# A change to a kernel

A Trainium2 kernel in raw Bass. Each change is traced through the code before it is run; then its result is given, and at the end why.

## The inputs

From the reference program:

~~~python
D_MODEL = 1024
BATCH = 1
SEQ = 256
DEPTH = 2
HEAD_DIM = 64
ROT_DIM = HEAD_DIM // 4
ROPE_THETA = 500000.0
NORM_EPS = 1e-6
NEG_INF = -1e30
MOBA_HEADS = 8
MOBA_BLOCK = 256
MOBA_TOPK = 3
MOBA_Q_CHUNK = 32
NSA_HEADS = 8
NSA_KV_HEADS = 2
NSA_GROUP = NSA_HEADS // NSA_KV_HEADS
NSA_CMP_LEN = 32
NSA_CMP_STRIDE = 16
NSA_CMP_HIDDEN = 256
NSA_SEL_BLOCK = 64
NSA_SEL_TOPK = 16
NSA_WINDOW = 512
NSA_Q_CHUNK = 32
NSA_FORCE = 1e4
DIFF_HEADS = 8
DIFF_QK_DIM = HEAD_DIM
DIFF_V_DIM = 2 * HEAD_DIM
DIFF_Q_CHUNK = 128
FFN_HIDDEN = -(-8 * D_MODEL // (3 * 256)) * 256
MOBA_W = MOBA_HEADS * HEAD_DIM
NSA_Q_W = NSA_HEADS * HEAD_DIM
NSA_KV_W = 3 * 2 * NSA_KV_HEADS * HEAD_DIM
NSA_GATE_W = 3 * NSA_HEADS
SPARSE_IN = 3 * MOBA_W + NSA_Q_W + NSA_KV_W + NSA_GATE_W
SPARSE_SPLITS = [MOBA_W, 2 * MOBA_W, 3 * MOBA_W, 3 * MOBA_W + NSA_Q_W, 3 * MOBA_W + NSA_Q_W + NSA_KV_W]
SPARSE_OUT = MOBA_W + NSA_Q_W
DIFF_OUT = DIFF_HEADS * DIFF_V_DIM
GRID_W = 64
CTX_LEN = 256
def setup_inputs(seed=0):
    out = dict(first_inputs(seed))
    for name, value in second_inputs(seed + 1).items():
        if name != "x":
            out[name + "_2"] = value
    return out
def setup_inputs(seed=0):
    import zlib
    import numpy as np
    out = dict(_drawn_inputs(seed))
    spreads = {}
    factors = {'attn_norm': 4.057,
     'moba_q_norm': 8.0,
     'moba_k_norm': 8.0,
     'nsa_q_norm': 8.0,
     'nsa_k_norm': 8.0,
     'nsa_cmp_pos': 7.296,
     'diff_q_norm': 8.0,
     'diff_k_norm': 8.0,
     'diff_out_norm': 5.885,
     'ctx_2': 4.216,
     'norm_g_2': 4.592,
     'pool_scale_2': 8.0,
     'attn_q_g_2': 28.529,
     'attn_k_g_2': 27.093,
     'final_g_2': 8.243}
    for name, (base, spread) in spreads.items():
        noise = np.random.default_rng([zlib.crc32(name.encode()), seed]).standard_normal(out[name].shape)
        drawn = base * np.exp(spread * noise) if base else spread * noise
        out[name] = __import__('jax').numpy.asarray(drawn.astype(out[name].dtype))
    for name, factor in factors.items():
        out[name] = (out[name] * factor).astype(out[name].dtype)
    return out
~~~

## The kernel

This version passes the check below. Parts that the changes do not touch are left out, as marked.

~~~python
from contextlib import ExitStack
import numpy as np
import concourse.bass as bass
from concourse import mybir
F32 = mybir.dt.float32
F32R = mybir.dt.float32r
BF16 = mybir.dt.bfloat16
I32 = mybir.dt.int32
ALU = mybir.AluOpType
ACT = mybir.ActivationFunctionType
AX = mybir.AxisListType.X
P = 128
D = 1024
S = 256
TT = S // P
# ... lines 16 to 18 left out
HD = 64
# ... lines 20 to 22 left out
EPS = 1e-6
# ... lines 24 to 30 left out
CONST_COLS = {}
# ... lines 32 to 34 left out
    CONST_COLS[_name] = (_at, _at + _n)
    _at += _n
NCONST = _at
# ... lines 38 to 81 left out
def build(nc, x, c, positions, ada_w, ada_b, attn_norm, ffn_norm, ffn_w_gate, ffn_w_up, ffn_w_down,
# ... lines 83 to 88 left out
    with stack:
        def sb(name, shape, dt=F32):
            return stack.enter_context(nc.sbuf_tensor(name, shape, dt))
        sems = {}
        def sem(name):
            if name not in sems:
                sems[name] = stack.enter_context(nc.semaphore(name))
            return sems[name]
# ... lines 97 to 101 left out
        work = sb("work", [P, 16384])
# ... lines 103 to 107 left out
        cst = sb("cst", [P, NCONST])
# ... lines 109 to 115 left out
        gains = sb("gains", [P, 8, HD])
        gains2 = sb("gains2", [P, 2, HD2])
# ... lines 118 to 122 left out
        lam_p = sb("lam_p", [P, 4, HD])
        lam_s = sb("lam_s", [P, 8])
        mark = sb("mark", [P, 4])
        stat = sb("stat", [P, 64])
        rstat = sb("rstat", [P, 64])
# ... lines 128 to 132 left out
        hbuf = sb("hbuf", [P, 2, 512])
        rowsum = sb("rowsum", [P, 48])
        rowmax = sb("rowmax", [P, 2, 4])
# ... lines 136 to 143 left out
        def const(name):
            a, b = CONST_COLS[name]
            return cst[:, a:b]
        def wk(a, n):
            return work[:, a:a + n]
# ... lines 149 to 164 left out
        KC, KS, KW, VC, MV, VS, VW, NG = 1536, 1664, 1792, 1920, 2048, 2560, 2688, 2816
# ... lines 166 to 168 left out
        kvl = wk(2048, 2048).rearrange("p (t n) -> p t n", t=TT)
        q3 = wk(4096, 2048).rearrange("p (t n) -> p t n", t=TT)
# ... lines 171 to 175 left out
        def seg(name, kind, srcs, count, width=1024):
# ... lines 177 to 181 left out
        for n, parts in enumerate(SP_PARTS):
# ... lines 183 to 206 left out
        def unit_parts(s_, i, dst):
# ... lines 208 to 211 left out
            if kind in ("row", "down"):
                parts, col = [], 0
# ... lines 214 to 232 left out
        tile0_done, quarter_done = sem("tile0_done"), sem("quarter_done")
# ... lines 234 to 240 left out
        def end_of(name):
            return by_name[name]["base"] + by_name[name]["count"] - 1
# ... lines 243 to 273 left out
        for _ in range(8):
# ... lines 275 to 284 left out
        for _ in range(4):
# ... lines 286 to 294 left out
        for _ in range(12):
# ... lines 296 to 326 left out
        act_emptied, dve_emptied = sem("act_emptied"), sem("dve_emptied")
        act_count, dve_count = [0], [0]
# ... lines 329 to 363 left out
        SPARSE_TURNS = [(0, 0, "act"), (2, 1, "dve"), (4, 3, "act"), (6, 0, "dve"),
                        (14, 4, "blocks"), (16, 5, "blocks"), (12, 3, "act"), (8, 6, "dve"), (10, 2, "act")]
        TURNED_BY = {e: [g for g, s_ in enumerate(SPARSE_TURNS) if s_[2] == e] for e in ("act", "dve")}
# ... lines 367 to 374 left out
        def att(stage):
            a = Att()
            a.n = stage
            a.scores, a.negmax, a.exps = sem(f"a{stage}_scores"), sem(f"a{stage}_negmax"), sem(f"a{stage}_exps")
# ... lines 379 to 381 left out
            a.width = 512 if stage == 3 else 384
            a.maps = 1 if stage == 1 else 2
            a.lag = 1 if stage == 3 else 2
            a.scaled = sem(f"a{stage}_scaled")
            base = {0: 12288, 1: 10240, 3: 10240}[stage]
            a.depth = 3 if stage == 0 else 2
            a.p = wk(base, 2 * a.depth * a.width).rearrange("p (b m n) -> p b m n", b=a.depth, m=2)
            base += 2 * a.depth * a.width
            if stage == 1:
                a.mix = wk(base, 2 * a.width).rearrange("p (b m n) -> p b m n", b=2, m=1)
                base += 2 * a.width
            a.pt = wk(base, 2 * a.maps * a.width).rearrange("p (b m n) -> p b m n", b=2, m=a.maps)
            a.scale = float(HD2 if stage == 3 else HD) ** -0.5
# ... lines 395 to 400 stand in the diff
            if layer == 0:
                if n == 0:
                    views = [r0[:, t, 0:1024].rearrange("p (a b d) -> p a b d", a=2, b=8) for t in range(TT)]
                else:
                    views = [r0[:, t, 1024:VC].rearrange("p (a b d) -> p a b d", a=1, b=14) for t in range(TT)]
                return views, HD, [wk(7728 + 1024 * t, 1024) for t in range(TT)], gains[:, 0:2, :] if n == 0 else None, n
            if layer == 1:
                views = [r1[:, t, 1024 * n:1024 * n + 1024].rearrange("p (a b d) -> p a b d", a=1, b=16) for t in range(TT)]
                return views, HD, [wk(6144 + 2048 * t, 1024) for t in range(TT)], gains[:, 6 + n:7 + n, :], 5 + n
            rows, gn, nh = ((kvc, 1, 4), (q3, 0, 8), (kvl, 1, 4))[n]
            views = [rows[:, t, 0:nh * P].rearrange("p (a b d) -> p a b d", a=1, b=nh) for t in range(TT)]
            return views, HD2, [wk(6144 + 1024 * t, 1024) for t in range(TT)], gains2[:, gn:gn + 1, :], 14 + n
        def squares_of(views, sq):
            a, b, d = views[0].shape[1:4]
            return [q[:, 0:a * b * d].rearrange("p (a b d) -> p a b d", a=a, b=b) for q in sq]
        block = stack.enter_context(nc.Block())
        @block.sync
        def _(sp):
            ld = sem("small_params")
            sp.dma_start(cst[:, :], consts).then_inc(ld, 16)
# ... lines 421 to 450 left out
            def small_loads():
                g = sem("gains_landed")
                rows = [moba_q_norm[0:1], moba_k_norm[0:1], nsa_q_norm[0:1], nsa_k_norm[0, 0:1], nsa_k_norm[0, 1:2],
                        nsa_k_norm[0, 2:3], diff_q_norm[0:1], diff_k_norm[0:1]]
                for n, row in enumerate(rows):
                    sp.dma_start(gains[:, n, :], row.to_broadcast([P, HD])).then_inc(g, 16)
                sp.dma_start(gains2[:, 0, :], attn_q_g_2[0:1].to_broadcast([P, HD2])).then_inc(g, 16)
                sp.dma_start(gains2[:, 1, :], attn_k_g_2[0:1].to_broadcast([P, HD2])).then_inc(g, 16)
                sp.dma_start(gain_o[:, :], diff_out_norm[0:1].to_broadcast([P, HD2])).then_inc(g, 16)
                for n in range(4):
                    sp.dma_start(lam_p[:, n, :], diff_lambda[0, n:n + 1].to_broadcast([P, HD])).then_inc(g, 16)
# ... lines 462 to 475 left out
            sp.dma_start(final_g, final_g_2.rearrange("(a n) -> a n", a=1).to_broadcast([P, D])).then_inc(sem("final_landed"), 16)
# ... lines 477 to 483 left out
        def _(act):
# ... lines 485 to 490 left out
            def link(ins):
                chained[0] += 1
                ins.then_inc(chain, 1)
                act.wait_ge(chain, chained[0])
            def split_half(u, h):
                s_ = seg_of(u)
                w = unit_width(s_)
                part = slice(h * w // 2, (h + 1) * w // 2)
                nc.scalar.activation(whi[:, u % SPLIT_SLOTS, part], raw_view("w", u)[:, part], ACT.Copy).then_inc(hi_ready, 1)
            def split_to(last):
                while split_next[0] <= min(last, UNITS - 1):
                    u = split_next[0]
                    split_next[0] += 1
                    raw_wait(act, "w", u)
                    if u >= SPLIT_SLOTS:
                        act.wait_ge(unit_done, u - SPLIT_SLOTS + 1)
                    for h in range(2):
                        split_half(u, h)
# ... lines 509 to 515 left out
            def hidden_out(s_, i):
                u = s_["base"] + i
                tag = s_["name"][2:]
                if s_["kind"] == "pair":
# ... lines 520 to 524 left out
                    nc.scalar.activation(hbuf[:, n % 2, :], ps[:, H_BANKS[i % 4], :], ACT.Silu).then_inc(hact_done, 1)
                else:
# ... lines 527 to 529 left out
                    nc.scalar.activation(hbuf[:, b, :], ps[:, H_BANKS[i % 4], :], ACT.Relu).then_inc(hact_done, 1)
                    act.wait_ge(hact_done, hid_base[tag] + i + 1)
                    at = 512 * i
                    nc.scalar.activation(hid[:, at:at + 512], hbuf[:, b, :], ACT.Square).then_inc(hid_done, 1)
# ... lines 534 to 551 left out
            def square_heads(layer, n):
                views, _, sq, _, panel = heads_of(layer, n)
                act.wait_ge(act_emptied, act_count[panel + 1])
                act.wait_ge(dve_emptied, dve_count[panel + 1])
                for v, q in zip(views, squares_of(views, sq)):
                    nc.scalar.activation(q, v, ACT.Square).then_inc(head_squares, 1)
            def row_segment(name, hold=2, heads=None, hooks=None):
                s_ = by_name[name]
                last = end_of(name)
                split_to(s_["base"] + 2)
                for i in range(s_["count"] - 1):
                    split_to(min(s_["base"] + i + 3, last + hold))
                    if i == 0 and heads is not None:
                        square_heads(*heads)
                    if hooks is not None and i in hooks:
                        hooks[i]()
            def sparse_turn(g):
                r, bank, _ = SPARSE_TURNS[g]
                act.wait_ge(sem("turned0"), g + 1)
                nc.scalar.activation(qt0[:, r:r + 2, :].rearrange("p a b -> p (a b)"), ps[:, bank, :], ACT.Copy).then_inc(sem("turn_act0"), 1)
            def panel_rows(rows, col, width):
                act.wait_ge(tile0_done, ROW_PANELS.index(panel_no[0]) + 1)
                for h in range(2):
                    w = min(512, width - 512 * h)
                    nc.scalar.activation(rows[:, 0, col + 512 * h:col + 512 * h + w], ps[:, D_BANKS[h], 0:w], ACT.Copy).then_inc(act_emptied, 1)
            def next_panel():
                panel_no[0] += 1
            def norm_rows():
# ... lines 580 to 588 left out
                def square(t, h):
                    if n > 0:
                        act.wait_ge(sem("res_ready"), 4 * RESIDUALS_BEFORE[n] - 3 + 2 * t + h)
                    nc.scalar.activation(junk[:, 2 * t + h, :], res[:, strm, t, 512 * h:512 * h + 512], ACT.Square, scale=1.0 / 32.0,
                                         accum_out=sums[:, n % 2, t, h:h + 1]).then_inc(sem("squares"), 1)
# ... lines 594 to 603 left out
                if n < len(NORMS):
                    act.wait_ge(sem("rstd0"), n + 1)
                    for h in range(2):
                        cols = slice(512 * h, 512 * h + 512)
                        nc.scalar.activation(xn[:, 0, cols], res[:, strm, 0, cols], ACT.Identity, bias=0.0, scale=rstat[:, 0:1]).then_inc(sem("xn_ready0"), 1)
# ... lines 609 to 625 left out
            def gate():
                e = gate_no[0]
                gate_no[0] += 1
                if e > 0:
                    act.wait_ge(dve_emptied, dve_count[res_panels[e - 1] + 1])
# ... lines 631 to 639 left out
            def sparse_attention():
                a = ATT[0]
                def exps(i):
                    act.wait_ge(a.negmax, i + 1)
                    if i >= a.depth:
                        act.wait_ge(a.turned, i - a.depth + 1)
                    for m in range(2):
                        for lo, hi, r in ((0, 128, 0), (128, 384, 1)):
                            ins = nc.scalar.activation(a.p[:, i % a.depth, m, lo:hi], ps[:, 2 * (i % 2) + m, lo:hi], ACT.Exp, scale=a.scale,
                                                       bias=rowmax[:, i % 2, 2 * m + r:2 * m + r + 1],
                                                       accum_out=rowsum[:, 4 * i + 2 * m + r:4 * i + 2 * m + r + 1])
                    ins.then_inc(a.exps, 1)
                def copy_pt(i):
# ... lines 653 to 655 left out
                    nc.scalar.activation(a.pt[:, i % 2, :, :], ps[:, 4:6, 0:a.width], ACT.Copy).then_inc(a.pT, 1)
# ... lines 657 to 659 left out
                for i in range(a.steps + a.lag + 1):
                    if i < a.steps:
                        exps(i)
                    if i == 2:
                        act.wait_ge(extra_used, 4 * CMP_AFTER + 4)
                        nc.scalar.activation(hide, ps[0:64, 6, 256:512], ACT.Exp, scale=-1.0).then_inc(sem("cmp_exp1"), 1)
                    if i == 6:
                        act.wait_ge(sem("cmp_shift"), 1)
                        nc.scalar.activation(cmp_s, cmp_s, ACT.Exp, scale=float(HD) ** -0.5).then_inc(sem("cmp_exp"), 1)
# ... lines 669 to 672 left out
                    if i in (8, 9):
                        split_to(end_of("in0_2") + i - 7)
            def attention(stage):
                a = ATT[stage]
                def exps(i):
                    act.wait_ge(a.negmax, i + 1)
                    if i >= 2:
                        if stage == 1:
                            act.wait_ge(a.mixed, i - 1)
                        else:
                            act.wait_ge(a.turned, i - 1)
                    for m in range(2):
                        bank = 2 * (i % 2) + m
                        if stage == 3:
                            spans = ((0, 512, 0),)
                        else:
                            spans = ((0, 128, 0), (128, 384, 1))
# ... lines 690 to 697 stand in the diff
                    if i >= 2:
                        act.wait_ge(a.pv, i - 1)
                    if stage == 1:
                        src = ps[:, 4 + i % 2, 0:a.width]
                        dst = a.pt[:, i % 2, 0, :]
                    else:
                        src = ps[:, 4:6, 0:a.width]
                        dst = a.pt[:, i % 2, :, :]
                    nc.scalar.activation(dst, src, ACT.Copy).then_inc(a.pT, 1)
                for i in range(a.steps + a.lag + 1):
                    if i < a.steps:
# ... lines 709 to 716 left out
            for n, (blk, col) in enumerate(((0, 96), (1, 104), (1, 112))):
                ins = nc.scalar.activation(cpad[:, blk, :, n // 2:n // 2 + 1], paramT[:, col:col + 8].rearrange("p (k a) -> p k a", a=1), ACT.Silu)
# ... lines 719 to 724 left out
            split_to(0)
# ... lines 726 to 729 left out
            for n, w in enumerate((1024, 1024, 792)):
                row_segment(f"in0_{n}", hold=0 if n == 2 else 2, heads=(0, n - 1) if n else None,
                            hooks={1: gate, 2: early_turns} if n == 2 else None)
                panel_rows(r0, 1024 * n, w)
                next_panel()
                if n < 2:
                    split_to(end_of(f"in0_{n}") + 3)
            for g in TURNED_BY["act"][2:]:
                sparse_turn(g)
            act.wait_ge(dve_emptied, 6)
            act.wait_ge(act_emptied, 6)
            nc.scalar.activation(gsig[:, :, :], r0[:, :, NG:SP_IN], ACT.Exp, scale=-1.0).then_inc(sem("gsig_exp"), 1)
            sparse_attention()
            row_segment("out0", hold=1)
            next_panel()
            norm(end_of("out0") + 3)
            stream("up0")
            stream("down0", hold_last=True)
            next_panel()
            norm(end_of("down0") + 3)
            for n in range(3):
                row_segment(f"in1_{n}", heads=(1, n - 1) if n else None)
                panel_rows(r1, 1024 * n, 1024)
# ... lines 753 to 760 stand in the diff
            out_turn(1)
            row_segment("out1", hold=1)
            next_panel()
            norm(end_of("out1") + 3)
            stream("up1")
            stream("down1", hold_last=True)
            next_panel()
            for s_ in range(2):
                norm(end_of("down1" if s_ == 0 else "down20") + 3)
                gate_no[0] += 1
                next_panel()
                norm(end_of(f"pool{s_}") + 3)
# ... lines 773 to 775 left out
            norm(end_of("down21") + 3)
            row_segment("kvc")
            panel_rows(kvc, 0, 1024)
            next_panel()
            norm(end_of("kvc") + 3)
            for n, (name, rows) in enumerate((("q3", q3), ("kvl", kvl))):
                row_segment(name, heads=(3, n))
                panel_rows(rows, 0, 1024)
                next_panel()
                if name == "kvl":
                    square_heads(3, 2)
                if name == "q3":
                    split_to(end_of(name) + 3)
# ... lines 789 to 800 left out
        def _(pool):
# ... lines 802 to 813 left out
            def pool_loads(name):
                lo_wait(pool, by_name[name]["base"] + by_name[name]["count"] - 1, 1)
                pool.dma_start(wk(0, 2048), pool_mats).then_inc(sem("pool_landed"), 16)
                pool.dma_start(wk(2048, D), pool_scale_2[0:1].to_broadcast([P, D])).then_inc(sem("pool_landed"), 16)
# ... lines 818 to 826 left out
        def _(dve):
# ... lines 828 to 841 left out
            def link(ins):
                need(put(ins))
            def vector_out(n=1):
                for _ in range(n):
                    g = vector_no[0]
                    vector_no[0] += 1
                    dve.wait_ge(extra_used, EXTRA.index(("ada", g, 3)) + 1)
                    dve.wait_ge(bias_landed[g % MOD_SLOTS], bias_count(g))
                    m = modrow[:, g % MOD_SLOTS, :]
                    nc.vector.tensor_tensor(m, ps[:, ADA_BANK, 0:256], m, ALU.add).then_inc(mod_rows, 1)
# ... lines 852 to 865 left out
            def split_to(last):
                while split_next[0] <= min(last, UNITS - 1):
                    u = split_next[0]
                    split_next[0] += 1
                    w = unit_width(seg_of(u))
                    for h in range(2):
                        part = slice(h * w // 2, (h + 1) * w // 2)
                        dve.wait_ge(hi_ready, 2 * u + h + 1)
                        nc.vector.tensor_tensor(wlo[:, u % SPLIT_SLOTS, part], raw_view("w", u)[:, part], whi[:, u % SPLIT_SLOTS, part].bitcast(F32),
                                                ALU.subtract).then_inc(lo_ready, 1)
            def split_hidden(s_, i):
                d = down_index(s_["base"] + i)
                dve.wait_ge(act_hi_ready, d + 1)
                nc.vector.tensor_tensor(act_lo[:, d % 2, :], hid[:, 512 * i:512 * i + 512], act_hi[:, d % 2, :].bitcast(F32), ALU.subtract).then_inc(act_lo_ready, 1)
            def hidden_out(s_, i):
# ... lines 881 to 888 left out
                nc.vector.tensor_tensor(hid[:, at:at + 512], ps[:, H_BANKS[i % 4], :], hbuf[:, n % 2, :], ALU.mult).then_inc(hid_done, 1)
# ... lines 890 to 907 left out
            def row_segment(name, hold=2, heads=None):
                s_ = by_name[name]
                last = end_of(name)
                split_to(s_["base"] + 2)
                for i in range(s_["count"]):
                    if i < s_["count"] - 1:
                        split_to(min(s_["base"] + i + 3, last + hold))
                    if heads is not None:
                        heads(i)
            def panel_rows(rows, col, width):
                dve.wait_ge(unit_done, panel_end[panel_no[0]])
                panel_no[0] += 1
                for h in range(2):
                    w = min(512, width - 512 * h)
                    nc.vector.tensor_copy(rows[:, 1, col + 512 * h:col + 512 * h + w], ps[:, D_BANKS[2 + h], 0:w]).then_inc(dve_emptied, 1)
            def half_sum(t):
# ... lines 924 to 926 left out
                nc.vector.tensor_scalar(root[:, 2 + t:3 + t], sums[:, n % 2, t, 0:1], EPS, None, ALU.add).then_inc(sem("half_sum"), 1)
            def residual(strm, follow=True):
# ... lines 929 to 941 left out
                for t in range(TT):
                    for h in range(2):
# ... lines 944 to 950 left out
                        nc.vector.tensor_tensor(tmp[:, t, cols], ps[:, D_BANKS[q], :], gate_b[:, cols], ALU.mult).then_inc(dve_emptied, 1)
                        dve.wait_ge(dve_emptied, dve_count[n] + q + 1)
                        nc.vector.tensor_tensor(res[:, strm, t, cols], res[:, strm, t, cols], tmp[:, t, cols], ALU.add).then_inc(sem("res_ready"), 1)
                dve.wait_ge(sem("res_ready"), 4 * gate_no[0])
            def rsqrt(n):
                x, y, z = stat[:, 0:n], rstat[:, 0:n], nwt[:, 0:n]
                link(nc.vector.tensor_scalar(nwt_i[:, 0:n], stat[:, 0:n].bitcast(I32), 1, None, ALU.logical_shift_right))
                link(nc.vector.tensor_scalar(rstat[:, 0:n].bitcast(I32), nwt_i[:, 0:n], -1.0, float(0x5F3759DF), ALU.mult, ALU.add))
                nc.vector.tensor_scalar(x, x, -0.5, None, ALU.mult)
                for _ in range(3):
                    link(nc.vector.tensor_tensor(z, y, y, ALU.mult))
                    link(nc.vector.tensor_tensor(z, z, x, ALU.mult))
                    link(nc.vector.scalar_tensor_tensor(out=y, in0=z, scalar=1.5, in1=y, op0=ALU.add, op1=ALU.mult))
# ... lines 964 to 994 left out
            def norm_columns():
                n = norm_no[0] - 1
                strm, l, f = NORMS[n]
                if n in PLAIN:
                    s_ = (n - 4) // 2
                    dve.wait_ge(sem("pool_landed"), 32 * (s_ + 1))
                    for h in range(2):
                        dve.wait_ge(gate_psum, 2 * (4 + 2 * s_) + h + 1)
                        nc.vector.tensor_tensor(gate_b[:, 512 * h:512 * h + 512], ps[:, D_BANKS[h], :], wk(2048 + 512 * h, 512), ALU.mult).then_inc(sem("pool_gate"), 1)
# ... lines 1004 to 1008 left out
                def low(ks):
                    assert ks.stop - ks.start <= 2
                    nc.vector.tensor_tensor(hT_lo[:, ks, :], full[:, ks, :], hT_hi[:, ks, :].bitcast(F32), ALU.subtract).then_inc(sem("hT_ready"), 1)
# ... lines 1012 to 1025 left out
            def head_norm(layer, h, parts):
                views, width, sq, g, _ = heads_of(layer, h)
                a, b = views[0].shape[1], views[0].shape[2]
                nh = a * b
                n = TT * nh
                def total(t):
                    return nc.vector.tensor_reduce(stat[:, t * nh:(t + 1) * nh], sq[t][:, 0:nh * width].rearrange("p (h d) -> p h d", h=nh), AX, ALU.add)
                def scaled(t):
                    r = rstat[:, t * nh:(t + 1) * nh].rearrange("p (a b c) -> p a b c", a=a, b=b).to_broadcast([P, a, b, width])
                    return nc.vector.tensor_tensor(views[t], views[t], r, ALU.mult)
                def gained(t):
                    if g is None:
                        q = r0[:, t, 1024:KC].rearrange("p (a b d) -> p a b d", a=1, b=8)
                        k = r0[:, t, KC:VC].rearrange("p (a b d) -> p a b d", a=3, b=2)
                        nc.vector.tensor_tensor(q, q, gains[:, 2:3, :].rearrange("p a (c d) -> p a c d", c=1).to_broadcast([P, 1, 8, width]), ALU.mult)
                        return nc.vector.tensor_tensor(k, k, gains[:, 3:6, :].rearrange("p a (c d) -> p a c d", c=1).to_broadcast([P, 3, 2, width]), ALU.mult)
                    return nc.vector.tensor_tensor(views[t], views[t], g.rearrange("p a (c d) -> p a c d", c=1).to_broadcast([P, a, b, width]), ALU.mult)
                for part in parts:
                    if part == 0:
                        dve.wait_ge(head_squares, TT * (HEADS.index((layer, h)) + 1))
                        total(0)
                        link(total(1))
                    elif part == 1:
                        link(nc.vector.tensor_scalar(stat[:, 0:n], stat[:, 0:n], 1.0 / width, EPS, ALU.mult, ALU.add))
                        rsqrt(n)
                        link(scaled(0))
                    elif part == 2:
                        scaled(1)
                        link(gained(0))
                    else:
                        link(gained(1))
                return views
            def rotate(views, cos, sin, tmp, half):
                for v, c_, s_, z in zip(views, cos, sin, tmp):
                    a, b = v.shape[1], v.shape[2]
                    x1, x2 = v[:, :, :, 0:half], v[:, :, :, half:2 * half]
                    cb, sb_ = c_.to_broadcast([P, a, b, half]), s_.to_broadcast([P, a, b, half])
                    zz = [z[:, n * a * b * half:(n + 1) * a * b * half].rearrange("p (a b d) -> p a b d", a=a, b=b) for n in range(4)]
                    nc.vector.tensor_tensor(zz[0], x1, cb, ALU.mult)
                    nc.vector.tensor_tensor(zz[1], x2, sb_, ALU.mult)
                    nc.vector.tensor_tensor(zz[2], x2, cb, ALU.mult)
                    link(nc.vector.tensor_tensor(zz[3], x1, sb_, ALU.mult))
                    nc.vector.tensor_tensor(x1, zz[0], zz[1], ALU.subtract)
                    ins = nc.vector.tensor_tensor(x2, zz[2], zz[3], ALU.add)
                link(ins)
# ... lines 1071 to 1076 left out
            def sparse_turn(g):
                r, bank, _ = SPARSE_TURNS[g]
# ... lines 1079 to 1082 left out
            def compression_blocks():
                posT = paramT[:, 64:96].rearrange("p (s k c e) -> p s k c e", s=2, c=1, e=1)
                for s_ in range(2):
                    dve.wait_ge(sem("turned0"), 5 + s_)
                    src = ps[:, 4 + s_, :].rearrange("p (g n k a) -> p k g n a", g=2, k=8, a=2)
                    for kh in range(2):
                        dst = blk[:, s_, 8 * kh:8 * kh + 8, 0:30].rearrange("p k (g n) -> p k g n", g=2)
                        nc.vector.tensor_tensor(dst, src[:, :, :, kh:kh + NCMP, 0],
                                                posT[:, s_, 8 * kh:8 * kh + 8].to_broadcast([P, 8, 2, NCMP]), ALU.add).then_inc(sem("cmp_blocks"), 1)
            def compression(i):
# ... lines 1093 to 1103 left out
                elif i == 4:
                    dve.wait_ge(sem("cmp_kv"), 1)
                    for m in range(2):
                        rows = slice(64 * m, 64 * m + 64)
                        nc.vector.tensor_copy(kcs[rows, 16 * m:16 * m + NCMP], ps[rows, ADA_BANK, 128 + NCMP * m:128 + NCMP * (m + 1)]).then_inc(sem("cmp_k_sb"), 1)
                    nc.vector.tensor_copy(vcr[0:NCMP, :], ps[0:NCMP, ADA_BANK, 256:384]).then_inc(sem("cmp_v_sb"), 1)
                elif i == 5:
# ... lines 1111 to 1114 left out
                    nc.vector.tensor_tensor(flat, flat, cmp_m[:, :].rearrange("p (h c) -> p h c", c=1).to_broadcast([P, 16, 16]), ALU.subtract).then_inc(sem("cmp_shift"), 1)
                elif i == 6:
                    dve.wait_ge(sem("cmp_vrep"), 1)
                    nc.vector.tensor_tensor(vbd, ps[:, ADA_BANK, 0:128].rearrange("p (c x) -> p c x", c=1).to_broadcast([P, 4, P]),
                                            const("headmask").rearrange("p (j x) -> p j x", j=4), ALU.mult).then_inc(sem("cmp_vbd"), 1)
# ... lines 1120 to 1129 left out
                    nc.vector.tensor_tensor(flat, flat, cmp_m[:, :].rearrange("p (h c) -> p h c", c=1).to_broadcast([P, 16, 16]), ALU.mult).then_inc(sem("cmp_p"), 1)
# ... lines 1131 to 1133 left out
            def sparse_attention():
                a = ATT[0]
                def maxima(i):
# ... lines 1137 to 1143 left out
                    nc.vector.tensor_scalar(rowmax[:, i % 2, :], rowmax[:, i % 2, :], -a.scale, None, ALU.mult).then_inc(a.negmax, 1)
                def scale(i):
# ... lines 1146 to 1156 left out
                def out_lo(i):
                    k = pair_of(i)
                    dve.wait_ge(sem("out_hi0"), k + 1)
                    nc.vector.tensor_tensor(hT_lo[:, k, :], ps[:, 6, 0:S], hT_hi[:, k, :].bitcast(F32), ALU.subtract).then_inc(sem("out_lo0"), 1)
                for i in range(a.steps + a.lag + 2):
# ... lines 1162 to 1165 left out
                    if i == 0:
# ... lines 1167 to 1171 left out
                        link(nc.vector.tensor_scalar(gsig[:, :, :], gsig[:, :, :], 1.0, None, ALU.add))
# ... lines 1173 to 1175 left out
                    if 1 <= i <= a.steps:
                        scale(i - 1)
                    compression(i)
                    if i == 15:
                        columns(0, 1)
                    if i in (8, 9):
                        split_to(end_of("in0_2") + i - 7)
            def attention(stage):
                a = ATT[stage]
                def maxima(i):
                    dve.wait_ge(a.scores, i + 1)
                    b = 2 * (i % 2)
                    if i >= 2:
# ... lines 1189 to 1195 stand in the diff
                        link(nc.vector.tensor_reduce(mx[:, :, 1], ps[:, b:b + 2, 128:384], AX, ALU.max))
                        nc.vector.tensor_scalar(rowmax[:, i % 2, :], rowmax[:, i % 2, :], -a.scale, None, ALU.mult).then_inc(a.negmax, 1)
                def mix(i):
                    dve.wait_ge(a.exps, i + 1)
                    if i >= 2:
                        dve.wait_ge(a.turned, i - 1)
                    cf = coef[:, i % 2, :]
                    link(nc.vector.reciprocal(cf, rowsum[:, 4 * i:4 * i + 4]))
                    link(nc.vector.tensor_scalar(cf[:, 2:4], cf[:, 2:4], lam_s[:, 4:5], None, ALU.mult))
                    for lo, hi, r in ((0, 128, 0), (128, 384, 1)):
                        ins = nc.vector.tensor_scalar(a.mix[:, i % 2, 0, lo:hi], a.p[:, i % 2, 1, lo:hi], cf[:, 2 + r:3 + r], None, ALU.mult)
                    link(ins)
                    for lo, hi, r in ((0, 128, 0), (128, 384, 1)):
                        ins = nc.vector.scalar_tensor_tensor(out=a.mix[:, i % 2, 0, lo:hi], in0=a.p[:, i % 2, 0, lo:hi], scalar=cf[:, r:r + 1],
                                                             in1=a.mix[:, i % 2, 0, lo:hi], op0=ALU.mult, op1=ALU.subtract)
                    ins.then_inc(a.mixed, 1)
                def take(i):
                    dve.wait_ge(a.pv, i + 1)
                    if stage == 1:
# ... lines 1215 to 1217 left out
                        o2 = hbuf[:, i % 2, 0:2 * P].rearrange("p (t d) -> p t d", t=TT)
                        link(nc.vector.tensor_tensor(o2, o, o, ALU.mult))
                        nc.vector.tensor_reduce(stat[:, TT * i:TT * i + TT], o2, AX, ALU.add)
                    else:
                        cf = coef[:, i % 2, 0:2]
                        link(nc.vector.reciprocal(cf, rowsum[:, 2 * i:2 * i + 2]))
                        nc.vector.tensor_tensor(q3[:, :, i * P:(i + 1) * P], ps[:, 6, 0:256].rearrange("p (t d) -> p t d", t=TT),
                                                cf.rearrange("p (t c) -> p t c", c=1).to_broadcast([P, TT, P]), ALU.mult).then_inc(a.taken, 1)
# ... lines 1226 to 1235 left out
            def out_turn(stage):
                for b in range(4):
                    dve.wait_ge(sem(f"out_hi{stage}"), b + 1)
                    nc.vector.tensor_tensor(hT_lo[:, 2 * b:2 * b + 2, :], ps[:, H_BANKS[b], :].rearrange("p (k n) -> p k n", k=2),
                                            hT_hi[:, 2 * b:2 * b + 2, :].bitcast(F32), ALU.subtract).then_inc(sem(f"out_lo{stage}"), 1)
            nc.vector.memset(params[:, :], 0.0).then_inc(sem("params_zero"), 1)
            nc.vector.memset(zero16[:, :], 0.0).then_inc(hid_done, 2)
            nc.vector.memset(mark[:, :], 0.0).then_inc(hact_done, 2)
            nc.vector.memset(cpad[:, :, :, :], 0.0)
            nc.vector.memset(modrow[:, :, :], 0.0).then_inc(sem("modrow_zero"), 1)
            nc.vector.memset(lam_s[:, :], 0.0).then_inc(sem("zeros_set"), 1)
            dve.wait_ge(sem("small_params"), 128)
            nc.vector.tensor_copy(ident_r[:, :], ident)
            nc.vector.tensor_copy(causal_r[:, :], const("causal")).then_inc(sem("cst_r"), 1)
# ... lines 1250 to 1270 left out
            nc.vector.memset(mark[:, 2:3], 0.0).then_inc(sem("angles"), 1)
# ... lines 1272 to 1279 left out
            def heads0(n, parts):
# ... lines 1281 to 1283 left out
                views = head_norm(0, n, parts)
                if 3 in parts:
                    rotate([v[:, :, :, 0:16] for v in views], cosv, sinv, rot0, 8)
                    nc.vector.memset(mark[:, 1:2], 0.0).then_inc(sem("heads0"), 1)
            def panel_work(n, i):
# ... lines 1289 to 1291 left out
                elif n == 1:
# ... lines 1293 to 1300 left out
            for n, w in enumerate((1024, 1024, 792)):
                row_segment(f"in0_{n}", hold=0 if n == 2 else 2, heads=lambda i: panel_work(n, i))
                panel_rows(r0, 1024 * n, w)
                if n == 1:
                    vector_out()
                if n < 2:
                    split_to(end_of(f"in0_{n}") + 3)
            sparse_attention()
            row_segment("out0", hold=1)
            residual(0)
            norm(end_of("out0") + 3)
            stream("up0")
# ... lines 1313 to 1318 stand in the diff
                if i == 3:
                    rotate([v[:, :, :, 0:16] for v in views], cosv, sinv, [z[:, 0:512] for z in rot1], 8)
            for n in range(3):
                row_segment(f"in1_{n}", heads=(lambda i: heads1(n - 1, i) if i < 3 else None) if n else None)
                panel_rows(r1, 1024 * n, 1024)
                if n < 2:
# ... lines 1325 to 1340 stand in the diff
            n = TT * ATT[1].steps
            link(nc.vector.tensor_scalar(stat[:, 0:n], stat[:, 0:n], 1.0 / HD2, EPS, ALU.mult, ALU.add))
            rsqrt(n)
            for h in range(ATT[1].steps):
                for t in range(TT):
                    o = r1[:, t, h * P:(h + 1) * P]
                    ins = nc.vector.scalar_tensor_tensor(out=o, in0=o, scalar=rstat[:, TT * h + t:TT * h + t + 1], in1=gain_o[:, :], op0=ALU.mult, op1=ALU.mult)
                if h % 2 == 1:
                    ins.then_inc(sem("rows1"), 1)
            out_turn(1)
            row_segment("out1", hold=1)
            residual(0)
            norm(end_of("out1") + 3)
# ... lines 1354 to 1359 stand in the diff
                    columns(2, 1)
                residual(s_)
                norm(end_of(f"pool{s_}") + 3)
                stream(f"up2{s_}")
                stream(f"down2{s_}", hold_last=True)
                residual(s_, follow=s_ == 1)
            norm(end_of("down21") + 3)
# ... lines 1367 to 1392 stand in the diff
            columns(3, 1)
            out_turn(3)
            row_segment("out3", hold=1)
            residual(0)
            norm(end_of("out3") + 3, 0)
            stream("up3")
            stream("down3")
            residual(0)
            norm_rows()
            dve.wait_ge(sem("rstd0"), len(NORMS) + 1)
            dve.wait_ge(sem("final_landed"), 16)
            for t in range(TT):
                for h in range(2):
                    cols = slice(512 * h, 512 * h + 512)
                    nc.vector.scalar_tensor_tensor(out=xn[:, t, cols], in0=res[:, 0, t, cols], scalar=rstat[:, t:t + 1], in1=final_g[:, cols],
                                                   op0=ALU.mult, op1=ALU.mult).then_inc(sem("out_ready"), 1)
        @block.tensor
        def _(pe):
# ... lines 1411 to 1421 left out
            def fed_wait(k):
                if fed[0] is not None and k in fed[0][2]:
                    if k == 1 and fed[0][3] is not None:
                        fed[0][3]()
                    pe.wait_ge(fed[0][0], fed[0][1] + fed[0][2].index(k) + 1)
# ... lines 1427 to 1462 left out
            def emptied(n, t):
# ... lines 1464 to 1467 left out
                if t == 0:
                    if act_count[n]:
                        pe.wait_ge(act_emptied, act_count[n])
                    if PANEL_KIND[n - 1] == "res":
                        pe.wait_ge(dve_emptied, dve_count[n])
                elif dve_count[n]:
                    pe.wait_ge(dve_emptied, dve_count[n])
            def row_segment(name, hook=None):
                s_ = by_name[name]
                n = panel_no[0]
                panel_no[0] += 1
                w = s_["width"]
                for i in range(4):
                    u = s_["base"] + i
                    res_kind = PANEL_KIND[n] == "res"
                    for t, h, kk in BY_TILE if i == 0 or i == 3 and not res_kind else BY_QUARTER if i == 3 else BY_K:
                        k = 2 * i + kk
                        if t == 0 and h == 0:
                            fed_wait(k)
                            unit_wait(u, kk)
                        if k == 0 and h == 0:
                            emptied(n, t)
                            if name == "out0" and t == 1:
                                pe.wait_ge(sem("out_lo0"), KT)
                        wd = min(512, w - 512 * h)
                        c0 = kk * w + 512 * h
                        ins = three(ps[:, D_BANKS[2 * t + h], 0:wd], hT_hi[:, k, t * P:(t + 1) * P], hT_lo[:, k, t * P:(t + 1) * P],
                                    whi[:, u % SPLIT_SLOTS, c0:c0 + wd], wlo[:, u % SPLIT_SLOTS, c0:c0 + wd], k == 0, k == KT - 1)
                        if k == KT - 1 and res_kind and (t, h) != (1, 1):
                            ins.then_inc(quarter_done, 1)
                        if k == KT - 1 and not res_kind and (t, h) == (0, 1):
                            ins.then_inc(tile0_done, 1)
                    ins.then_inc(unit_done, 1)
                    if hook is not None:
                        hook(i)
                fed[0] = None
# ... lines 1504 to 1619 left out
            def attention(stage):
# ... lines 1621 to 1624 left out
                def scores(i):
# ... lines 1626 to 1631 left out
                    else:
                        for m in range(2):
                            mm(ps[:, banks[m], 0:256], ident_r[:, :], causal_r[:, :], start=True, stop=False, skip_group_check=True)
                        for at, tq, tk in ((0, 0, 0), (1, 1, 1), (2, 1, 0)):
                            for m in range(2):
                                q, k, _ = operands(i, m)
# ... lines 1638 to 1654 left out
                def values(i):
# ... lines 1656 to 1664 left out
                    else:
                        for m in range(a.maps):
                            _, _, v = operands(i, m)
# ... lines 1668 to 1685 left out
            def sparse_turn(g):
                r, bank, _ = SPARSE_TURNS[g]
# ... lines 1688 to 1702 left out
            def compression(i):
# ... lines 1704 to 1741 left out
                elif i == 6:
                    pe.wait_ge(sem("cmp_shift"), 1)
                    mm(ps[:, ADA_BANK, 0:128], const("spread")[0:NCMP, :], vcr[0:NCMP, :], start=True, stop=True).then_inc(sem("cmp_vrep"), 1)
# ... lines 1745 to 1820 left out
            def out_turn(stage):
                rows = out_rows[stage]
# ... lines 1823 to 1862 left out
            pe.wait_ge(sem("heads1"), 1)
# ... lines 1864 to 1908 left out
            pe.wait_ge(sem("heads3"), 1)
# ... lines 1910 to 1937 left out
~~~

## The check

Each version is built for the chip and then run in the instruction-level simulator with its race detector on. The run must end, and the outputs must be finite and agree with the reference within bounds. A version can fail by a data race, a semaphore race, a deadlock, NaN or inf, wrong values, a read of memory that it has not written, or a refusal by the build. The simulator fills memory that was never written with NaN and refuses most reads of bytes that still belong to an earlier tile.

## Change 1, to the kernel above

~~~diff
--- before.py
+++ after.py
@@ -395,6 +395,9 @@
             return a
         ATT = {n: att(n) for n in (0, 1, 3)}
         out_rows = {1: r1, 3: q3}
+        turn_q = cst[:, CONST_COLS["headmask"][0]:CONST_COLS["headmask"][1]].rearrange("p (f t b d) -> p f t b d", f=4, t=TT, b=2)
+        turn_k = gains[:, :, :].rearrange("p (f t) (b d) -> p f t b d", f=4, b=2)
+        q_scale = rstat[:, 48:64]
         HEADS = [(0, 0), (0, 1), (1, 0), (1, 1), (3, 0), (3, 1), (3, 2)]
         head_squares = sem("head_squares")
         def heads_of(layer, n):
@@ -690,8 +693,9 @@
                         for lo, hi, r in spans:
                             col = 4 * i + 2 * m + r if stage != 3 else 2 * i + m
                             bias = rowmax[:, i % 2, 2 * m + r:2 * m + r + 1] if stage != 3 else rowmax[:, i % 2, m:m + 1]
+                            scale = q_scale[:, 8 * m + i:8 * m + i + 1] if stage == 3 else a.scale
                             ins = nc.scalar.activation(a.p[:, i % 2, m, lo:hi], ps[:, bank, lo:hi], ACT.Exp, bias=bias,
-                                                       scale=a.scale, accum_out=rowsum[:, col:col + 1])
+                                                       scale=scale, accum_out=rowsum[:, col:col + 1])
                     ins.then_inc(a.exps, 1)
                 def copy_pt(i):
                     act.wait_ge(a.turned, i + 1)
@@ -753,8 +757,9 @@
                 next_panel()
                 if n < 2:
                     split_to(end_of(f"in1_{n}") + 3)
-            act.wait_ge(sem("lam_sum"), 1)
-            nc.scalar.activation(lam_s[:, 2:4], lam_s[:, 0:2], ACT.Exp).then_inc(sem("lam_exp"), 1)
+                if n == 0:
+                    act.wait_ge(sem("lam_sum"), 1)
+                    nc.scalar.activation(lam_s[:, 2:4], lam_s[:, 0:2], ACT.Exp).then_inc(sem("lam_exp"), 1)
             gate()
             turns(1)
             attention(1)
@@ -1189,7 +1194,8 @@
                         dve.wait_ge(a.exps, i - 1)
                     if stage == 3:
                         link(nc.vector.tensor_reduce(rowmax[:, i % 2, 0:2], ps[:, b:b + 2, :], AX, ALU.max))
-                        nc.vector.tensor_scalar(rowmax[:, i % 2, 0:2], rowmax[:, i % 2, 0:2], -a.scale, None, ALU.mult).then_inc(a.negmax, 1)
+                        nc.vector.scalar_tensor_tensor(out=rowmax[:, i % 2, 0:2], in0=rowmax[:, i % 2, 0:2], scalar=-1.0,
+                                                       in1=q_scale[:, i:i + 9:8], op0=ALU.mult, op1=ALU.mult).then_inc(a.negmax, 1)
                     else:
                         mx = rowmax[:, i % 2, :].rearrange("p (m r) -> p m r", r=2)
                         nc.vector.tensor_reduce(mx[:, :, 0], ps[:, b:b + 2, 0:128], AX, ALU.max)
@@ -1313,6 +1319,10 @@
             stream("down0", hold_last=True)
             residual(0)
             norm(end_of("down0") + 3)
+            lp = lam_p[:, :, :].rearrange("p (a b) d -> p a b d", b=2)
+            lt = hbuf[:, 0, 0:128].rearrange("p (a d) -> p a d", a=2)
+            link(nc.vector.tensor_tensor(lt, lp[:, :, 0, :], lp[:, :, 1, :], ALU.mult))
+            nc.vector.tensor_reduce(lam_s[:, 0:2], lt, AX, ALU.add).then_inc(sem("lam_sum"), 1)
             rot1 = [wk(10240 + 1024 * t, 1024) for t in range(TT)]
             def heads1(n, i):
                 views = head_norm(1, n, (i,))
@@ -1325,16 +1335,12 @@
                     split_to(end_of(f"in1_{n}") + 3)
                 if n:
                     heads1(n - 1, 3)
+            nc.vector.memset(mark[:, 1:2], 0.0).then_inc(sem("heads1"), 1)
             vector_out()
-            lp = lam_p[:, :, :].rearrange("p (a b) d -> p a b d", b=2)
-            lt = hbuf[:, 0, 0:128].rearrange("p (a d) -> p a d", a=2)
-            link(nc.vector.tensor_tensor(lt, lp[:, :, 0, :], lp[:, :, 1, :], ALU.mult))
-            nc.vector.tensor_reduce(lam_s[:, 0:2], lt, AX, ALU.add).then_inc(sem("lam_sum"), 1)
             dve.wait_ge(sem("lam_exp"), 1)
             link(nc.vector.tensor_tensor(lam_s[:, 4:5], lam_s[:, 2:3], lam_s[:, 3:4], ALU.subtract))
             link(nc.vector.tensor_scalar(lam_s[:, 4:5], lam_s[:, 4:5], LAM_INIT, None, ALU.add))
             link(nc.vector.tensor_scalar(gain_o[:, :], gain_o[:, :], 1.0 - LAM_INIT, None, ALU.mult))
-            nc.vector.memset(mark[:, 1:2], 0.0).then_inc(sem("heads1"), 1)
             turns(1)
             attention(1)
             columns(1, 1)
@@ -1354,6 +1360,11 @@
             stream("up1")
             stream("down1", hold_last=True)
             residual(0)
+            for n, table in ((0, turn_q), (1, turn_k)):
+                g = gains2[:, n, :].rearrange("p (c b s d) -> p c b s d", c=1, b=2, s=2)
+                for f, (trig_, part) in enumerate((("ax_cos", 0), ("ax_sin", 1), ("ax_cos", 1), ("ax_sin", 0))):
+                    nc.vector.tensor_tensor(table[:, f], const(trig_).rearrange("p (t b d) -> p t b d", t=TT, b=2),
+                                            g[:, :, :, part, :].to_broadcast([P, TT, 2, 32]), ALU.mult)
             for s_ in range(2):
                 norm(end_of("down1" if s_ == 0 else "down20") + 3)
                 if s_ == 0:
@@ -1367,26 +1378,50 @@
             row_segment("kvc")
             panel_rows(kvc, 0, 1024)
             norm(end_of("kvc") + 3)
-            acos = [const("ax_cos").rearrange("p (t a b d) -> p t a b d", t=TT, a=1, b=2)[:, t] for t in range(TT)]
-            asin = [const("ax_sin").rearrange("p (t a b d) -> p t a b d", t=TT, a=1, b=2)[:, t] for t in range(TT)]
-            rot3 = [wk(8192 + 2048 * t, 2048) for t in range(TT)]
-            def heads3(n, parts):
-                views = head_norm(3, n, parts)
-                if n > 0 and 3 in parts:
-                    nh = views[0].shape[2]
-                    rows = q3 if n == 1 else kvl
-                    rv = [rows[:, t, 0:nh * P].rearrange("p (a b d) -> p a b d", a=nh, b=2) for t in range(TT)]
-                    rotate(rv, acos, asin, [z[:, 0:nh * 256] for z in rot3], 32)
-            for n, (name, rows) in enumerate((("q3", q3), ("kvl", kvl))):
-                row_segment(name, heads=lambda i: heads3(n, range(i, min(i + 1, 3))))
-                panel_rows(rows, 0, 1024)
-                if name == "q3":
-                    split_to(end_of(name) + 3)
-                heads3(n, (3,))
-            heads3(2, range(2))
+            def turned_heads(n, t):
+                rows, nh, table = ((q3, 8, turn_q), (kvl, 4, turn_k))[n - 1]
+                v = rows[:, t, 0:nh * P].rearrange("p (a b d) -> p a b d", a=nh, b=2)
+                x1, x2 = v[:, :, :, 0:32], v[:, :, :, 32:64]
+                by = [table[:, f, t:t + 1].to_broadcast([P, nh, 2, 32]) for f in range(4)]
+                panel = heads_of(3, n)[4]
+                dve.wait_ge(act_emptied, act_count[panel + 1])
+                dve.wait_ge(dve_emptied, dve_count[panel + 1])
+                zz = [wk(8192 + 2048 * t + 512 * f, nh * 64).rearrange("p (a b d) -> p a b d", a=nh, b=2) for f in range(4)]
+                for f, x in enumerate((x1, x2, x2, x1)):
+                    ins = nc.vector.tensor_tensor(zz[f], x, by[f], ALU.mult)
+                link(ins)
+                dve.wait_ge(head_squares, TT * HEADS.index((3, n)) + t + 1)
+                nc.vector.tensor_tensor(x1, zz[0], zz[1], ALU.subtract)
+                return nc.vector.tensor_tensor(x2, zz[2], zz[3], ALU.add)
+            def roots(n):
+                views, width, sq, _, _ = heads_of(3, n)
+                nh = views[0].shape[2]
+                dve.wait_ge(head_squares, TT * (HEADS.index((3, n)) + 1))
+                for t in range(TT):
+                    ins = nc.vector.tensor_reduce(stat[:, t * nh:(t + 1) * nh], sq[t][:, 0:nh * width].rearrange("p (h d) -> p h d", h=nh), AX, ALU.add)
+                link(ins)
+                link(nc.vector.tensor_scalar(stat[:, 0:TT * nh], stat[:, 0:TT * nh], 1.0 / width, EPS, ALU.mult, ALU.add))
+                rsqrt(TT * nh)
+            def heads3(i):
+                if i < 2:
+                    turned_heads(1, i)
+                elif i == 2:
+                    roots(1)
+                    link(nc.vector.tensor_scalar(q_scale, rstat[:, 0:16], ATT[3].scale, None, ALU.mult))
+            row_segment("q3", heads=lambda i: head_norm(3, 0, range(i, min(i + 1, 3))))
+            panel_rows(q3, 0, 1024)
+            split_to(end_of("q3") + 3)
+            head_norm(3, 0, (3,))
+            row_segment("kvl", heads=heads3)
+            panel_rows(kvl, 0, 1024)
+            turned_heads(2, 0)
+            link(turned_heads(2, 1))
             vector_out()
-            heads3(2, range(2, 4))
-            nc.vector.memset(mark[:, 1:2], 0.0).then_inc(sem("heads3"), 1)
+            roots(2)
+            for t in range(TT):
+                k = kvl[:, t, 0:512].rearrange("p (h d) -> p h d", h=4)
+                ins = nc.vector.tensor_tensor(k, k, rstat[:, 4 * t:4 * t + 4].rearrange("p (h c) -> p h c", c=1).to_broadcast([P, 4, P]), ALU.mult)
+            ins.then_inc(sem("heads3"), 1)
             vector_out()
             turns(3)
             attention(3)
~~~

### Trace

1. The hunks in order.
   - Setup: `turn_q` lies on the headmask columns of `cst`, `turn_k` on all of `gains`, and `q_scale` on `rstat[:, 48:64]`.
   - ACT `exps`: stage 3 takes a per-partition `scale`.
   - ACT: `lam_exp` moves from after the `in1` loop to trip n == 0.
   - DVE `maxima`: stage 3 multiplies by -1 and `q_scale`.
   - DVE: the lambda products, `hbuf` scratch and `lam_sum` move before `in1_0`.
   - DVE: the `heads1` increment moves before `vector_out()` and the `lam_exp` wait.
   - DVE after `down1`: eight products fill the tables.
   - DVE: `heads3` is rewritten with `turned_heads` and `roots`, and q3 stays unnormalised.

2. Shapes of the tables. `const("headmask")` is read as 4 by 128 columns, so it holds 512. `turn_q` needs 4·2·2·32 = 512. `gains` is [P, 8, 64], and (f t)(b d) = (4·2)(2·32) matches. The trig constants were viewed as (t a b d) with t=2, a=1, b=2, so (t b d) gives the same order. `g[:, :, :, part, :]` is [P,1,2,32], broadcast to [P,2,2,32].

3. Do the tables destroy live data? The printed headmask read is in layer 0's `vbd` product. The gains are read in `head_norm` for layers 0 and 1, and layer 3 uses `gains2`. The writes come after `residual(0)` of `down1`, in the same DVE program, with many linked waits between. The reads of the tables in `turned_heads` come several linked norms later. `gains2` landed under a wait that is left out. No wait for it stood between the new place and the old read in the printed lines, apart from unrelated left-out bodies.

4. Is the rotation algebra right? The table order is cos·g1, sin·g2, cos·g2, sin·g1, and the sources are x1, x2, x2, x1. Hence x1' = x1·g1·cos − x2·g2·sin and x2' = x2·g2·cos + x1·g1·sin. This is the gain followed by the rotation. The reciprocal norm is one factor per row and head, so it commutes with both.

5. `q_scale` indexing. `roots(1)` puts tile t, head h at `8t+h`, so 16 values are multiplied by `ATT[3].scale`. In `exps`, `8*m+i` matches if m is the query tile. `take` uses `rowsum[:, 2*i:2*i+2]` as (t c), which fixes m = t. The maxima use `i:i+9:8`: columns 0,8 at i=0; 3,11 at i=3; 7,15 at i=7, inside 16. The factor is positive, so the maximum still bounds the scaled row, and bias = −max·scale agrees with the exponent's scale.

6. Is the scale operand legal, and who else writes it? The Trainium skill's ScalarE page allows scale and bias as per-partition pointers. The STT has an immediate scalar and two SBUF inputs starting at partition 0, so they share a quadrant. `rsqrt(n)` reaches n = 32 at most in the printed heads (2·16), below column 48. `roots(2)` writes columns 0 to 7. ACT reads `q_scale` behind `a.negmax`, which DVE increments after the linked write.

7. `turned_heads(1, t)`, run at i=0 and 1 of `kvl`. It waits for both emptied counts at panel 16, as `square_heads` does. The products only read q3 while ACT squares it. Then `head_squares` must reach 2·5+t+1 = 11 or 12 before q3 is overwritten. ACT squares tile 0 before tile 1, and that queue is strict FIFO. The scratch is 8192..10239 for t=0 and 10240..12287 for t=1, clear of squares at 6144..8191 and q3 at 4096..6143.

8. Could ACT wait for DVE while DVE waits here? ACT reaches `square_heads(3,1)` after `split_to(base+3)`. DVE has issued the matching lo parts by `split_to(base+3)` before calling `heads(0)`. PE therefore has what the slots need, and no cycle appears.

9. `turned_heads(2, t)` and `roots(2)`. Squares of kvl wait for the DVE emptying of kvl, which is issued after `roots(1)` with its linked chain, so the shared square area is free. The counts are 13 and 14. The reused scratch is separated from the earlier trips by the links of `roots(1)`. `link(turned_heads(2, 1))` completes the rotated keys before the final multiplication by `rstat[:, 4t:4t+4]`. `heads3` is attached to the last product, and q3 was finished earlier under links. Its wait on 14 also follows ACT's kvl copies.

10. The lambda move. `lt` uses `hbuf[:, 0, 0:128]` after `down0`; the use of `hbuf` by `up0` ended before the residual. `lam_s[:, 0:2]` is written, `lam_sum` rises, ACT waits after panel `in1_0` and raises `lam_exp`; DVE waits for it before using columns 2 and 3. `mix` uses `lam_s[:, 4:5]` in DVE's own linked order. `lam_sum` precedes DVE's `row_segment` call for `in1_0`, so no deadlock arises.

11. What did the old `heads1` order that the new one does not? Formerly it followed `lam_exp`, which ACT issued after copying tile 0 of `in1_2`. Now DVE's last ACT-dependent wait is `head_squares` for (1,1), which ACT raises before that copy. So does PE meet the V rows or PSUM banks too soon?

12. V tile 0 is used only in `values`, which consumes `pt` copied by ACT after its panel copies in program order. That order closes V if the left-out waits use `a.pT`, as its increment suggests. The PSUM side rests on the banks of `turns(1)` in lines left out. The early turns use banks 0, 1 and 3 while a row panel accumulates, so at least those are outside `D_BANKS`. `out_turn` uses `H_BANKS`. Whether `turns(1)` writes `D_BANKS[0:2]` before an ACT wait cannot be settled.

13. `vector_out()` now follows `heads1`. Its ADA bank read could meet a turn, but stage 3 already had a `vector_out()` after `heads3`, and attention uses banks 0 to 6 in the printed parts. The bank choice of stage 1 turns is again left out, so a small risk stays.

14. Weighing. No printed line shows wrong arithmetic, a missing write or a cycle. The riskiest new accesses are the q3 overwrite, closed by the `head_squares` wait at 11 and 12, and the earlier `heads1`, whose lost ACT order is only partly closed. The forecast is a pass; a data race in the panel's PSUM banks is the main alternative.

Verdict before the run: it passes the check (chance of passing: 64 in 100).

### Result

The version passed the check. It also gave the right result on a Trainium2 chip.

## Why change 1 passed

A near version failed with a data race:

~~~text
RaceCondition: Single-core race (core 0)
READ(work) without proper synchronization with prior op WRITE(work) which is Activation instruction #845, but this READ is only synchronized with Activation instructions through #844.
Prior Instruction I-2481 : ACT Activation wait:S[tile0_done]>=9 out=[dt.float32@work_set+2048:[[16384, 128], [1, 512]]] in=[dt.float32@ps_set+2048:[[4096, 128], [1, 512]], 0, 1, 0] func=ActivationFunctionType.Copy  update:S[act_emptied]++1
[cut]
~~~

From that version to this one:

~~~diff
--- before.py
+++ after.py
@@ -1384,4 +1384,7 @@
                 x1, x2 = v[:, :, :, 0:32], v[:, :, :, 32:64]
                 by = [table[:, f, t:t + 1].to_broadcast([P, nh, 2, 32]) for f in range(4)]
+                panel = heads_of(3, n)[4]
+                dve.wait_ge(act_emptied, act_count[panel + 1])
+                dve.wait_ge(dve_emptied, dve_count[panel + 1])
                 zz = [wk(8192 + 2048 * t + 512 * f, nh * 64).rearrange("p (a b d) -> p a b d", a=nh, b=2) for f in range(4)]
                 for f, x in enumerate((x1, x2, x2, x1)):
~~~

The easiest place to break was `turned_heads`. The removed layer-3 path read head rows only after `head_norm`'s `head_squares` wait, and ACT's `square_heads` itself waits for both emptied counts. The new products read the rows earlier, before their `head_squares` wait. What keeps them right are `dve.wait_ge(act_emptied, act_count[panel + 1])` and `dve.wait_ge(dve_emptied, dve_count[panel + 1])`.

The near version lacks exactly those lines. Its message names an ACT Copy gated by `tile0_done` >= 9. The ninth row panel is kvl (three `in0`, three `in1`, kvc, q3, kvl), and work+2048, in elements, is the start of kvl. So the write is `panel_rows(kvl, 0, 1024)`, tile 0, first half. The reader is not named: likely a product of `turned_heads(2, 0)`, which reads those 512 columns.

For q3 the missing wait was likely covered by chance: ACT issues the split of unit `end_of("q3") + 3` after its q3 copies, and DVE waits on that `hi_ready` before `turned_heads(1, 0)`. No such wait stands between the kvl copy and `turned_heads(2, 0)`.

The rule, from the code and the message: a reader on another engine must wait for the producing copy's semaphore, or for one that rises only after that copy is done.

The trace in hindsight. Step 7 found the deciding waits, but for q3 only. For kvl, where the near version raced, step 9 cites the wait on 14; that wait follows the products, so it cannot guard their reads, and the emptied waits do.

Step 11 is false: "DVE's last ACT-dependent wait is `head_squares` for (1,1)". DVE's `split_to` at i=1 and i=2 then waits on `hi_ready`, up to `last+2`. ACT raises those before its panel copy too, so the doubt stood.

Steps 12 and 13 rest on left-out bank choices; step 12's early turns are partly a guess. The message's ps+2048, in elements, puts `D_BANKS[0]` at bank 4. The pass settles the `heads1` and `vector_out()` doubts for the simulator.

To carry over. When a change makes an engine read rows before the wait that used to cover them indirectly, check each read, for every panel, against the semaphore of the copy that writes those rows.
